# A change to a kernel

A Trainium2 kernel in Tile. Each change is traced through the code before it is run; then its result is given, and at the end why.

## The inputs

From the reference program:

~~~python
D_MODEL = 1024
BATCH = 1
SEQ = 1024
DEPTH = 1
CHUNK = 64
Q_BLOCK = 128
SB_HEADS = 16
SB_HEAD_DIM = D_MODEL // SB_HEADS
SB_WIDTH = SB_HEADS * SB_HEAD_DIM
CONV_WIDTH = D_MODEL
CONV_K = 3
N_BRANCH = 2
FFN_HIDDEN = -(-8 * D_MODEL // (3 * 256)) * 256
IN_WIDTH = 3 * SB_WIDTH + 3 * CONV_WIDTH + N_BRANCH * D_MODEL
EPS = 1e-6
kernel_name = "stickbreak_shortconv_griffin_adaln_block"
_drawn_inputs = setup_inputs
def setup_inputs(seed: int = 0) -> dict:
    key = jax.random.key(seed)
    ks = jax.random.split(key, 18)
    f32 = jnp.float32
    def nrm(k, shape, fan_in):
        return jax.random.normal(k, shape, f32) * (fan_in ** -0.5)
    def gain(k, shape):
        return 1.0 + 0.02 * jax.random.normal(k, shape, f32)
    return {
        "x": jax.random.normal(ks[0], (BATCH, SEQ, D_MODEL), f32),
        "c": jax.random.normal(ks[1], (BATCH, D_MODEL), f32),
        "ada_w": nrm(ks[2], (DEPTH, D_MODEL, 6 * D_MODEL), D_MODEL),
        "ada_b": 0.02 * jax.random.normal(ks[3], (DEPTH, 6 * D_MODEL), f32),
        "ln1_g": gain(ks[4], (DEPTH, D_MODEL)),
        "w_in": nrm(ks[5], (DEPTH, D_MODEL, IN_WIDTH), D_MODEL),
        "q_norm_g": gain(ks[6], (DEPTH, SB_HEAD_DIM)),
        "k_norm_g": gain(ks[7], (DEPTH, SB_HEAD_DIM)),
        "conv_w": nrm(ks[8], (DEPTH, CONV_K, CONV_WIDTH), CONV_K),
        "w_branch_a": nrm(ks[9], (DEPTH, SB_WIDTH, D_MODEL), SB_WIDTH),
        "w_branch_b": nrm(ks[10], (DEPTH, CONV_WIDTH, D_MODEL), CONV_WIDTH),
        "w_out": nrm(ks[11], (DEPTH, D_MODEL, D_MODEL), D_MODEL),
        "ln2_g": gain(ks[12], (DEPTH, D_MODEL)),
        "w_ffn_gate": nrm(ks[13], (DEPTH, D_MODEL, FFN_HIDDEN), D_MODEL),
        "w_ffn_up": nrm(ks[14], (DEPTH, D_MODEL, FFN_HIDDEN), D_MODEL),
        "w_ffn_down": nrm(ks[15], (DEPTH, FFN_HIDDEN, D_MODEL), FFN_HIDDEN),
    }
def setup_inputs(seed=0):
    import zlib
    import numpy as np
    out = dict(_drawn_inputs(seed))
    spreads = {}
    factors = {'ln1_g': 2.738, 'q_norm_g': 8.0, 'k_norm_g': 8.0, 'ln2_g': 5.273}
    for name, (base, spread) in spreads.items():
        noise = np.random.default_rng([zlib.crc32(name.encode()), seed]).standard_normal(out[name].shape)
        drawn = base * np.exp(spread * noise) if base else spread * noise
        out[name] = __import__('jax').numpy.asarray(drawn.astype(out[name].dtype))
    for name, factor in factors.items():
        out[name] = (out[name] * factor).astype(out[name].dtype)
    return out
~~~

## The kernel

This version passes the check below. Parts that the changes do not touch are left out, as marked.

~~~python
from contextlib import ExitStack
import numpy as np
import concourse.bass as bass
import concourse.tile as tile
from concourse import mybir
from concourse.masks import make_identity
F32 = mybir.dt.float32
F32R = mybir.dt.float32r
AF = mybir.ActivationFunctionType
ALU = mybir.AluOpType
AX = mybir.AxisListType
PSUM = bass.MemoryType.PSUM
DRAM = bass.MemoryType.DRAM
P = 128
T = 1024
D = 1024
KT = D // P
H = 16
DH = 64
HID = 2816
NWARM = 8
SECS = (2, 4, 3, 5)
NH = HID // P
EPS = 1e-6
def block_kernel(tc, x, x_t, cols, ada_1, ada_2, ada_row, w_qkv, w_cg, w_a, w_b, w_o, w_g, w_u, w_d, out):
    nc = tc.nc
    st = ExitStack()
    const = st.enter_context(tc.tile_pool(name="const", bufs=1, reuse_waits="tile"))
    bigp = st.enter_context(tc.tile_pool(name="bigp", bufs=1, reuse_waits="tile"))
    drp = st.enter_context(tc.tile_pool(name="drp", bufs=1, space=DRAM))
    uid = [0]
    def nm(s):
        uid[0] += 1
        return f"{s}_{uid[0]}"
    def big():
        return bigp.tile([P, KT, 512], F32R, tag="big", bufs=4, name=nm("big"))
    wps = [None, 0, 0]
    def open_w(name, nraw, n):
        es = ExitStack()
        wps[:] = [es.enter_context(tc.tile_pool(name=name, bufs=1, reuse_waits="tile")), nraw, n]
        return es
    def load_w(src):
        wp, nraw, bufs = wps
        raw = wp.tile([P, 1024], F32, tag="raw", bufs=nraw, name=nm("raw"))
        nc.sync.dma_start(raw, src)
        hi = wp.tile([P, 1024], F32R, tag="whi", bufs=bufs, name=nm("whi"))
        lo = wp.tile([P, 1024], F32R, tag="wlo", bufs=bufs, name=nm("wlo"))
        nc.scalar.activation(hi, raw, AF.Copy)
        nc.vector.tensor_tensor(out=lo, in0=raw, in1=hi.bitcast(F32), op=ALU.subtract)
        return hi, lo
    d_q = [drp.tile([KT, P, T], F32, name=f"d_q{e}") for e in range(2)]
    d_k = [drp.tile([KT, P, T], F32, name=f"d_k{e}") for e in range(2)]
    d_v = drp.tile([H, P, KT, P], F32, name="d_v")
    d_yb = [[drp.tile([P, KT, 512], F32, name=f"d_yb{e}{n}") for n in range(2)] for e in range(2)]
    d_ya = [[drp.tile([P, KT, 512], F32, name=f"d_ya{e}{n}") for n in range(2)] for e in range(2)]
    d_sga = drp.tile([KT, P, T], F32, name="d_sga")
    d_sgb = drp.tile([KT, P, T], F32, name="d_sgb")
    d_mb = drp.tile([KT, P, T], F32, name="d_mb")
    d_g = [drp.tile([P, D], F32, name=f"d_g{e}") for e in range(2)]
    d_x1 = drp.tile([KT, P, D], F32, name="d_x1")
    dm = const.tile([P, D], F32, name="dm")
    nc.gpsimd.memset(dm, 0.0)
    ident = dm[:, D - P:]
    make_identity(nc, ident)
    ones = const.tile([P, P], F32, name="ones")
    nc.vector.memset(ones, 1.0)
    nhalf = const.tile([P, 8], F32, name="nhalf")
    nc.vector.memset(nhalf, -0.5)
    cst = const.tile([P, 82], F32, name="cst")
# ... lines 70 to 73 left out
    qgc, kgc = cst[:, 80:81], cst[:, 81:82]
    nc.vector.tensor_scalar(out=qgc, in0=qgc, scalar1=0.125, scalar2=None, op0=ALU.mult)
    mod = const.tile([P, 4, 8], F32, name="mod")
    rqs = ExitStack()
    rqp = rqs.enter_context(tc.tile_pool(name="rqp", bufs=1, side="right", reuse_waits="tile"))
    rq = rqp.tile([P, 2, 8, H], F32, name="rq")
    def rstd_of(ss, scale, pool, w, r=None, eng=nc.gpsimd):
        m = pool.tile([P, 8], F32, tag="rs_m", bufs=3, name=nm("rs_m"))
        if r is None:
            r = pool.tile([P, 8], F32, tag="rs_r", bufs=3, name=nm("rs_r"))[:, :w]
        eng.tensor_scalar(out=m[:, :w], in0=ss, scalar1=scale, scalar2=EPS, op0=ALU.mult, op1=ALU.add)
        nc.gpsimd.tensor_tensor(out=r, in0=m[:, :w], in1=nhalf[:, :w], op=ALU.pow)
        return r
    psA = ExitStack()
    pps = psA.enter_context(tc.tile_pool(name="psA", bufs=1, space=PSUM, reuse_waits="tile"))
    def ps_pj():
        return pps.tile([P, 512], F32, tag="pj", bufs=5, name=nm("pj"))
    def ps_tr():
        return pps.tile([P, 512], F32, tag="tr", bufs=2, name=nm("tr"))
    def ps_md():
        return pps.tile([P, 512], F32, tag="md", bufs=1, name=nm("md"))
    sw = open_w("wpa", 3, 6)
    def in_order(i0):
        prev = {}
        for i in nc.cur_bb.bb.instructions[i0:]:
            if i.engine in prev:
                tc.add_manual_dep(i, prev[i.engine].name,
                                  mybir.DependencyInfo(mybir.DependencyClass.NoSync, mybir.DependencyReason.DATA),
                                  reason="in_order")
            prev[i.engine] = i
    i0 = len(nc.cur_bb.bb.instructions)
    s1 = ExitStack()
    sp = s1.enter_context(tc.tile_pool(name="start", bufs=1, reuse_waits="tile"))
    csig = const.tile([P, 8], F32, name="csig")
    nc.scalar.activation(csig, ct, AF.Sigmoid)
    ca = const.tile([P, 8], F32, name="ca")
    nc.vector.tensor_tensor(out=ca, in0=ct, in1=csig, op=ALU.mult)
    xt = sp.tile([P, KT, T], F32, name="xt")
    sqb = bigp.tile([P, 4, T], F32, tag="big", bufs=4, name=nm("sqb"))
    adb = bigp.tile([P, 2, KT, 256], F32, tag="big", bufs=4, name=nm("adb"))
    for k in range(KT):
        nc.sync.dma_start(xt[:, k, :], x_t[k])
    wq = []
    MC0, MC, MS, NS1, NM = 3, 2, 4, 2, 2
    ads = []
    def load_ada(e):
        ad = adb[:, e] if e < 2 else sp.tile([P, KT, 256], F32, tag="ada", bufs=3, name=nm("ada"))
        nc.sync.dma_start(ad, ada_1[e])
        ads.append(ad)
    def load_wq(qt):
        wp, nraw, bufs = wps
        raw = wp.tile([P, 1024], F32, tag="raw", bufs=nraw, name=nm("raw"))
        nc.sync.dma_start(raw, w_qkv[0, qt])
        hi = wp.tile([P, 1024], F32R, tag="whi", bufs=bufs, name=nm("whi"))
        lo = wp.tile([P, 1024], F32R, tag="wlo", bufs=bufs, name=nm("wlo"))
        wraw.append(raw)
        wq.append((hi, lo))
    wraw = []
    def split_wq(k):
        cs = slice(k % 2 * 512, k % 2 * 512 + 512)
        hi, lo = wq[k // 2]
        nc.scalar.activation(hi[:, cs], wraw[k // 2][:, cs], AF.Copy)
        nc.gpsimd.tensor_tensor(out=lo[:, cs], in0=wraw[k // 2][:, cs], in1=hi[:, cs].bitcast(F32), op=ALU.subtract)
# ... lines 137 to 140 left out
    a1 = const.tile([P, 8], F32, name="a1")
    def mod_sums(e):
        ad = ads[e]
        acc = sp.tile([P, 256], F32, tag="acc", bufs=2, name=nm("acc"))
        accs[e] = acc
        nc.vector.tensor_scalar(out=acc, in0=ad[:, 0, :], scalar1=ca[:, 0:1], scalar2=None, op0=ALU.mult)
        yield
        for k in range(1, KT):
            nc.vector.scalar_tensor_tensor(out=acc, in0=ad[:, k, :], scalar=ca[:, k:k + 1], in1=acc,
                                           op0=ALU.mult, op1=ALU.add)
            yield
    accs = {}
    def mod_end(e):
        acc = accs.pop(e)
        ps = ps_md()
        for j in range(2):
            nc.tensor.matmul(ps[:, j:j + 1], acc[:, j * P:(j + 1) * P], ones[:, 0:1], start=True, stop=True)
        nc.vector.tensor_tensor(out=mod[:, 0:2, e], in0=ps[:, :2], in1=acol[:, 0:2, e], op=ALU.add)
        nc.vector.scalar_tensor_tensor(out=a1[:, e:e + 1], in0=mod[:, 1, e:e + 1], scalar=1.0,
                                       in1=ln1[:, e:e + 1], op0=ALU.add, op1=ALU.mult)
# ... lines 161 to 179 left out
    def bcast(n):
        for i in range(4):
            nc.tensor.matmul(rsp[n][:, i * P:(i + 1) * P], rts[n][:, i:i + 1].broadcast_to([P, P]), ident,
                             start=True, stop=True)
    rs = sp.tile([P, T], F32, name="rs")
    hh = [big() for n in range(2)]
    hl = [big() for n in range(2)]
    def mod_cols(m, acc, k0, kn):
        ps = ps_md()
        for j in range(kn):
            nc.tensor.matmul(ps[:, j:j + 1], acc[:, j * P:(j + 1) * P], ones[:, 0:1], start=True, stop=True)
        nc.vector.tensor_tensor(out=mod[:, m, k0:k0 + kn], in0=ps[:, :kn], in1=acol[:, m, k0:k0 + kn], op=ALU.add)
    def norm_x(k, n):
        src = xt[:, k, n * 512:(n + 1) * 512]
        nc.vector.tensor_tensor(out=src, in0=src, in1=rs[:, n * 512:(n + 1) * 512] if k else rsp[n], op=ALU.mult)
    def make_h(k, n):
        src = xt[:, k, n * 512:(n + 1) * 512]
        nc.scalar.activation(src, src, AF.Identity, scale=a1[:, k:k + 1], bias=mod[:, 0, k:k + 1])
        nc.scalar.activation(hh[n][:, k, :], src, AF.Copy)
        nc.gpsimd.tensor_tensor(out=hl[n][:, k, :], in0=src, in1=hh[n][:, k, :].bitcast(F32), op=ALU.subtract)
    def mm_tok(ps, i, w, k0, k1, parts=(0, 1, 2)):
        n, t0 = i // 4, (i % 4) * P
        for k in range(k0, k1):
            wh = w[k // 2][0][:, (k % 2) * 512:(k % 2) * 512 + 512]
            wl = w[k // 2][1][:, (k % 2) * 512:(k % 2) * 512 + 512]
            sh = hh[n][:, k, t0:t0 + P]
            sl = hl[n][:, k, t0:t0 + P]
            for q, (a, b) in enumerate(((sh, wh), (sh, wl), (sl, wh))):
                if q in parts:
                    nc.tensor.matmul(ps, a, b, start=(k == 0 and q == 0), stop=(k == KT - 1 and q == 2))
    NPRE = 7
    for _ in ms0:
        pass
    def sums(k):
        ms = mod_sums(k)
        for j in range(8):
            next(ms)
            if j in (3, 5):
                norm_x(k, j // 4)
            yield
# ... lines 220 to 229 left out
    for n in range(2):
        nc.scalar.activation(rs[:, n * 512:(n + 1) * 512], rsp[n], AF.Copy)
    make_h(0, 1)
    NPRE = 7
    pss = [ps_pj() for i in range(5)] + [ps_tr() for i in range(2)]
    def real(k, i0, i1):
        for parts in ((0,), (1,), (2,)):
            for i in range(i0, i1):
                mm_tok(pss[i], i, wq, k, k + 1, parts)
    for _ in ms:
        pass
    for k in range(KT - 1):
        if k + 2 < KT:
            ms = sums(k + 2)
            for j in range(MS):
                next(ms)
        mc = MC if k else MC0
        real(k, 0, mc)
        split_wq(k + 1)
# ... lines 249 to 252 left out
        for _ in ms:
            pass
        if k + 4 < KT:
            load_ada(k + 4)
            if k % 2 == 0:
                load_wq(k // 2 + 2)
    in_order(i0)
    s1.close()
    s2 = ExitStack()
    ap = s2.enter_context(tc.tile_pool(name="pha", bufs=1, reuse_waits="tile"))
    def mods_later():
        for sec in SECS:
            acc = ap.tile([P, D], F32, tag="macc", bufs=2, name=nm("macc"))
            for k in range(8):
                ad = ap.tile([P, D], F32, tag="mada", bufs=2, name=nm("mada"))
                nc.scalar.dma_start(ad, ada_2[SECS.index(sec), k])
                if k == 0:
                    nc.vector.tensor_scalar(out=acc, in0=ad, scalar1=ca[:, k:k + 1], scalar2=None, op0=ALU.mult)
                else:
                    nc.vector.scalar_tensor_tensor(out=acc, in0=ad, scalar=ca[:, k:k + 1], in1=acc,
                                                   op0=ALU.mult, op1=ALU.add)
                yield
            yield
            yield
            if sec in (3, 4):
                mod_cols(sec - 1, acc, 0, 8)
            else:
                e = 0 if sec == 2 else 1
                gb_ = ap.tile([P, D], F32, tag="mgb", bufs=1, name=nm("mgb"))
                nc.scalar.dma_start(gb_, ada_row[e:e + 1, :].broadcast_to([P, D]))
                for n in range(2):
                    ps = ps_md()
                    nc.tensor.matmul(ps, ones, acc[:, n * 512:(n + 1) * 512], start=True, stop=True)
                    nc.vector.tensor_tensor(out=gb_[:, n * 512:(n + 1) * 512], in0=ps,
                                            in1=gb_[:, n * 512:(n + 1) * 512], op=ALU.add)
                nc.scalar.dma_start(d_g[e], gb_)
            yield
    ml = mods_later()
    def finish_qk(ps, i, ch, is_k):
        sq = ap.tile([P, 512], F32, tag="qsq", bufs=2, name=nm("qsq"))
        nc.scalar.activation(sq, ps, AF.Square)
        ss = ap.tile([P, 8], F32, tag="qss", bufs=3, name=nm("qss"))
        nc.vector.tensor_reduce(out=ss, in_=sq.rearrange("p (h d) -> p h d", d=DH), op=ALU.add, axis=AX.X)
        qn = ap.tile([P, 512], F32, tag="qn", bufs=3, name=nm("qn"))
        if is_k:
            r = rstd_of(ss, 1.0 / DH, ap, 8)
            nc.vector.tensor_tensor(out=qn.rearrange("p (h d) -> p h d", d=DH),
                                    in0=ps.rearrange("p (h d) -> p h d", d=DH),
                                    in1=r.unsqueeze(2).broadcast_to([P, 8, DH]), op=ALU.mult)
        else:
            nc.scalar.activation(qn, ps, AF.Copy)
            rstd_of(ss, 1.0 / DH, ap, 8, rq[:, 0, i, 8 * ch:8 * ch + 8])
            nc.gpsimd.tensor_scalar(out=rq[:, 1, i, 8 * ch:8 * ch + 8], in0=rq[:, 0, i, 8 * ch:8 * ch + 8],
                                    scalar1=-1.0, scalar2=None, op0=ALU.mult)
        yield
        tr = ps_tr()
        for j in range(4):
            nc.tensor.transpose(tr[:, j * P:(j + 1) * P], qn[:, j * P:(j + 1) * P], ident)
        g = kgc if is_k else qgc
        dst = d_k if is_k else d_q
        hi = ap.tile([P, 512], F32R, tag="qhi", bufs=3, name=nm("qhi"))
        lo = ap.tile([P, 512], F32R, tag="qlo", bufs=3, name=nm("qlo"))
        nc.scalar.activation(hi, tr, AF.Identity, scale=g)
        nc.vector.scalar_tensor_tensor(out=lo, in0=tr, scalar=g, in1=hi.bitcast(F32), op0=ALU.mult, op1=ALU.subtract)
        for e, t in ((0, hi), (1, lo)):
            nc.scalar.dma_start(dst[e][4 * ch:4 * ch + 4, :, i * P:(i + 1) * P].rearrange("j p t -> p j t"),
                                t.rearrange("p (j t) -> p j t", j=4).bitcast(F32))
    def finish_v(ps, i, ch):
        vs = ap.tile([P, 8, P], F32R, tag="vs", bufs=2, name=nm("vs"))
        pv = ps.rearrange("p (h d) -> p h d", d=DH)
        nc.scalar.activation(vs[:, :, :DH], pv, AF.Copy)
        nc.vector.tensor_tensor(out=vs[:, :, DH:], in0=pv, in1=vs[:, :, :DH].bitcast(F32), op=ALU.subtract)
        nc.scalar.dma_start(d_v[8 * ch:8 * ch + 8, :, i, :].rearrange("h p d -> p h d"), vs.bitcast(F32))
    tails = []
    for cc in range(6):
        kind, ch = cc // 2, cc % 2
        w = wq if cc == 0 else [load_w(w_qkv[cc, j]) for j in range(4)]
        for i in ((5, 6, 0, 1, 2, 3, 4, 7) if cc == 0 else range(8)):
            if cc == 0 and i < NPRE:
                ps = pss[i]
                mm_tok(ps, i, w, 7, 8)
            else:
                ps = ps_pj()
                mm_tok(ps, i, w, 0, 8)
            while len(tails) >= 2:
                next(tails.pop(0), None)
            if kind < 2:
                tails.append(finish_qk(ps, i, ch, kind == 1))
                next(tails[-1])
            else:
                finish_v(ps, i, ch)
            if cc > 0:
                next(ml, None)
    for tl in tails:
        next(tl, None)
    for _ in ml:
        pass
    s2.close()
    sw.close()
    psA.close()
    psB = ExitStack()
    pps = psB.enter_context(tc.tile_pool(name="psB", bufs=1, space=PSUM, reuse_waits="tile"))
    sw = open_w("wpb", 2, 3)
    fpool = ExitStack()
    fp = fpool.enter_context(tc.tile_pool(name="phf", bufs=1, reuse_waits="tile"))
    fqpool = ExitStack()
    fq = fqpool.enter_context(tc.tile_pool(name="phg", bufs=1, reuse_waits="tile"))
    s3 = ExitStack()
    bp = s3.enter_context(tc.tile_pool(name="phb", bufs=1, reuse_waits="tile"))
    NPT = 3
    pts = [bp.tile([P, D + 1], F32, name=f"pt{j}") for j in range(NPT)]
    for pt in pts:
        nc.gpsimd.memset(pt[:, D:D + 1], 0.0)
    def att_load(h):
        pr, e0 = h // 2, (h % 2) * DH
        if e0 == 0:
            skl = bp.tile([P, T], F32R, tag="skl", bufs=1, name=nm("skl"))
            nc.sync.dma_start(skl.bitcast(F32), d_k[1][pr])
            hd["skl"] = skl
        sqt = bp.tile([P, T], F32R, tag="sq", bufs=2, name=nm("sqt"))
        skh = bp.tile([P, T], F32R, tag="skh", bufs=2, name=nm("skh"))
        vt = bp.tile([P, KT, P], F32R, tag="vt", bufs=2, name=nm("vt"))
        for e in range(2):
            r0 = e * DH if e0 == 0 else DH - e * DH
            nc.sync.dma_start(sqt[r0:r0 + DH].bitcast(F32), d_q[e][pr, e0:e0 + DH, :])
            nc.sync.dma_start(skh[e * DH:(e + 1) * DH].bitcast(F32), d_k[0][pr, e0:e0 + DH, :])
        nc.sync.dma_start(vt.bitcast(F32), d_v[h])
        hd[h] = (sqt, skh, hd["skl"], vt)
    hd = {}
    ats = {}
    sgs = {}
    def att_scores(h, i):
        e0 = (h % 2) * DH
        sqt, skh, skl, _ = hd[h]
        n = (i + 1) * P
        off = D - n
        pt = pts[(h * 8 + i) % NPT]
        sg = bp.tile([P, D], F32, tag="sg", bufs=NSG, name=nm("sg"))
        sgs[h, i] = sg
        for s0 in range(0, n, 512):
            m = min(512, n - s0)
            z = pps.tile([P, 512], F32, tag="z", bufs=NZ, name=nm("z"))
            nc.tensor.matmul(z[:, :m], sqt[:, i * P:(i + 1) * P], skh[:, s0:s0 + m], start=True, stop=False)
            nc.tensor.matmul(z[:, :m], sqt[e0:e0 + DH, i * P:(i + 1) * P], skl[e0:e0 + DH, s0:s0 + m], start=False, stop=True)
            nc.scalar.activation(pt[:, off + s0:off + s0 + m], z[:, :m], AF.Sigmoid, scale=rq[:, 1, i, h:h + 1])
            nc.scalar.activation(sg[:, s0:s0 + m], z[:, :m], AF.Sigmoid, scale=rq[:, 0, i, h:h + 1])
            if s0 + m < n:
                yield m / 512 * 0.43
        rev = slice(D - 1, off - 1 if off else None, -1)
        nc.vector.tensor_tensor_scan(out=pt[:, rev], data0=pt[:, rev], data1=dm[:, rev], initial=0.0,
# ... lines 403 to 405 left out
    def att_trans(h, i):
        sg = sgs.pop((h, i))
        for b0 in range(0, i + 1, 4):
            nb = min(4, i + 1 - b0)
            key = (h, i // 2, b0 // 4)
            if key not in ats:
                ats[key] = (bp.tile([P, 4, 256], F32R, tag="ath", bufs=3, name=nm("ath")),
                            bp.tile([P, 4, 256], F32R, tag="atl", bufs=3, name=nm("atl")))
            th, tl = ats[key]
            tr = pps.tile([P, 512], F32, tag="tr", bufs=NTR, name=nm("tr"))
# ... lines 416 to 423 left out
    def att_av(h, g):
        pr, e0 = h // 2, (h % 2) * DH
        vt = hd[h][3]
        o = pps.tile([P, 256], F32, tag="o", bufs=1, name=nm("o"))
# ... lines 428 to 432 left out
        tmp = bp.tile([DH, 256], F32, tag="otmp", bufs=1, name=nm("otmp"))
        yv = bp.tile([DH, 256], F32, tag="oy", bufs=2, name=nm("oy"))
        yh = bp.tile([DH, 256], F32R, tag="oyh", bufs=1, name=nm("oyh"))
        yl = bp.tile([DH, 256], F32R, tag="oyl", bufs=1, name=nm("oyl"))
# ... lines 437 to 444 left out
    NZ, NTR, NPJ, DAV, KQ = 3, 2, 2, 2, 2
    NSG = 2
# ... lines 447 to 461 left out
    def ps_f():
        return pps.tile([P, 512], F32, tag="pj", bufs=NPJ, name=nm("pj"))
    def mm_ch(ps, w, ah, al, k0=0, k1=KT):
        wh = w[0].rearrange("p (k m) -> p k m", k=KT)
        wl = w[1].rearrange("p (k m) -> p k m", k=KT)
        for k in range(k0, k1):
            nc.tensor.matmul(ps, wh[:, k, :], ah[:, k, :], start=(k == 0), stop=False)
            nc.tensor.matmul(ps, wh[:, k, :], al[:, k, :], start=False, stop=False)
            nc.tensor.matmul(ps, wl[:, k, :], ah[:, k, :], start=False, stop=(k == KT - 1))
    def fillers():
        for m in range(KT):
            u = fq.tile([P, T + 2], F32, tag="u", bufs=1, name=nm("u"))
# ... lines 474 to 476 left out
            for n in range(2):
                ps = ps_f()
                for kk in range(0, KT, KQ):
                    if kk:
                        yield 0.65 * KQ
                    mm_ch(ps, w, hh[n], hl[n], kk, kk + KQ)
                cs_ = fq.tile([P, 512], F32, tag="cc", bufs=2, name=nm("cc"))
                nc.scalar.activation(cs_, ps, AF.Copy)
                cs.append(cs_)
                yield 0.65 * KQ
            w = load_w(w_cg[2, m])
            for n in range(2):
                ps = ps_f()
                for kk in range(0, KT, KQ):
                    if kk:
                        yield 0.65 * KQ
                    mm_ch(ps, w, hh[n], hl[n], kk, kk + KQ)
                nc.vector.tensor_tensor(out=u[:, 2 + n * 512:514 + n * 512], in0=ps, in1=cs[n], op=ALU.mult)
                yield 0.65 * KQ
            w = load_w(w_cg[0, m])
            for n in range(2):
                y = fp.tile([P, 512], F32, tag="st", bufs=3, name=nm("cy"))
                s = n * 512
                nc.gpsimd.tensor_scalar(out=y, in0=u[:, s + 2:s + 514], scalar1=cw[:, m, 2:3], scalar2=None, op0=ALU.mult)
                nc.vector.scalar_tensor_tensor(out=y, in0=u[:, s + 1:s + 513], scalar=cw[:, m, 1:2], in1=y, op0=ALU.mult, op1=ALU.add)
                nc.vector.scalar_tensor_tensor(out=y, in0=u[:, s:s + 512], scalar=cw[:, m, 0:1], in1=y, op0=ALU.mult, op1=ALU.add)
                ps = ps_f()
                for kk in range(0, KT, KQ):
                    if kk:
                        yield 0.65 * KQ
                    mm_ch(ps, w, hh[n], hl[n], kk, kk + KQ)
                yb = y
                nc.vector.tensor_tensor(out=yb, in0=ps, in1=y, op=ALU.mult)
                yh = fq.tile([P, 512], F32R, tag="ybh", bufs=2, name=nm("ybh"))
                yl = fq.tile([P, 512], F32R, tag="ybl", bufs=2, name=nm("ybl"))
                nc.scalar.activation(yh, yb, AF.Copy)
                nc.gpsimd.tensor_tensor(out=yl, in0=yb, in1=yh.bitcast(F32), op=ALU.subtract)
                nc.scalar.dma_start(d_yb[0][n][:, m, :], yh.bitcast(F32))
                nc.scalar.dma_start(d_yb[1][n][:, m, :], yl.bitcast(F32))
                yield 0.65 * KQ
        for sec, dst in ((4, d_sgb), (3, d_sga)):
            for m in range(KT):
                w = load_w(w_cg[sec, m])
                for n in range(2):
                    ps = ps_f()
                    for kk in range(0, KT, KQ):
                        if kk:
                            yield 0.65 * KQ
                        mm_ch(ps, w, hh[n], hl[n], kk, kk + KQ)
                    s = fp.tile([P, 512], F32, tag="st", bufs=3, name=nm("sgo"))
                    nc.scalar.activation(s, ps, AF.Sigmoid)
                    nc.scalar.dma_start(dst[m, :, n * 512:(n + 1) * 512], s)
                    yield 0.65 * KQ
        yh, yl = [], []
        for n in range(2):
            yh.append(big())
            nc.sync.dma_start(yh[n].bitcast(F32), d_yb[0][n])
            yl.append(big())
            nc.sync.dma_start(yl[n].bitcast(F32), d_yb[1][n])
        for m in range(KT):
            w = load_w(w_b[m])
            for n in range(2):
                sb = fp.tile([P, 512], F32, tag="sgi", bufs=2, name=nm("sgi"))
                nc.sync.dma_start(sb, d_sgb[m, :, n * 512:(n + 1) * 512])
                ps = ps_f()
                for kk in range(0, KT, KQ):
                    if kk:
                        yield 0.65 * KQ
                    mm_ch(ps, w, yh[n], yl[n], kk, kk + KQ)
                mb = fp.tile([P, 512], F32, tag="st", bufs=3, name=nm("mb"))
                nc.vector.tensor_tensor(out=mb, in0=ps, in1=sb, op=ALU.mult)
                nc.scalar.dma_start(d_mb[m, :, n * 512:(n + 1) * 512], mb)
                yield 0.65 * KQ
    FILL = 6 * 16 * 5.2
    ATT = sum((i + 1) * 0.2175 + (i % 2) * (i + 1) * 0.22 for i in range(8)) * H
    fl = fillers()
    ta = tf = 0.0
    ratio = (FILL - 40.0) / ATT
    for ca_ in attention():
        ta += ca_
        while tf < ta * ratio:
            d_ = next(fl, None)
            if d_ is None:
                tf = 1e9
                break
            tf += d_
    for _ in fl:
        pass
    s3.close()
    rqs.close()
    fqpool.close()
    swx = ExitStack()
    wx = swx.enter_context(tc.tile_pool(name="wpx", bufs=1, side="right", reuse_waits="tile"))
    w_pre = []
    def preload_wo():
        for j in range(2):
            raw = wx.tile([P, 1024], F32, tag="raw", bufs=1, name=nm("raw"))
            cn = 1024 - 512 * j
            nc.sync.dma_start(raw[:, :cn], w_o[0, j, :, :cn])
            for k in range(2 - j):
                hi = wx.tile([P, 512], F32R, tag="whi", bufs=3, name=nm("whi"))
                lo = wx.tile([P, 512], F32R, tag="wlo", bufs=3, name=nm("wlo"))
                nc.scalar.activation(hi, raw[:, k * 512:(k + 1) * 512], AF.Copy)
                nc.vector.tensor_tensor(out=lo, in0=raw[:, k * 512:(k + 1) * 512], in1=hi.bitcast(F32), op=ALU.subtract)
                w_pre.append((hi, lo))
    s4 = ExitStack()
    cp = s4.enter_context(tc.tile_pool(name="phc", bufs=1, reuse_waits="tile"))
    yah = [cp.tile([P, KT, 512], F32R, name=f"yah{n}") for n in range(2)]
    yal = [cp.tile([P, KT, 512], F32R, name=f"yal{n}") for n in range(2)]
    for n in range(2):
        for k in range(KT):
            nc.sync.dma_start(yah[n][:, k, :].bitcast(F32), d_ya[0][n][:, k, :])
            nc.sync.dma_start(yal[n][:, k, :].bitcast(F32), d_ya[1][n][:, k, :])
    mh, mlo = [None] * 2, [None] * 2
    for m in range(KT):
# ... lines 592 to 594 left out
        for n in range(2):
            sa = fp.tile([P, 512], F32, tag="sgi", bufs=2, name=nm("sgi"))
            nc.sync.dma_start(sa, d_sga[m, :, n * 512:(n + 1) * 512])
            mb = fp.tile([P, 512], F32, tag="st", bufs=3, name=nm("mb"))
# ... lines 599 to 613 left out
    pps = psD.enter_context(tc.tile_pool(name="psD", bufs=1, space=PSUM, reuse_waits="tile"))
    sw = ExitStack()
    wp = sw.enter_context(tc.tile_pool(name="wpd", bufs=1, reuse_waits="tile"))
    s6 = ExitStack()
    dp = s6.enter_context(tc.tile_pool(name="phd", bufs=1, reuse_waits="tile"))
    def bank():
        return pps.tile([P, 512], F32, tag="e", bufs=8, name=nm("e"))
    def load_raw(src):
        raw = wp.tile([P, 1024], F32, tag="raw", bufs=3, name=nm("raw"))
        nc.sync.dma_start(raw, src)
        return raw
    def split(src):
        hi = wp.tile([P, 512], F32R, tag="whi", bufs=9, name=nm("whi"))
        lo = wp.tile([P, 512], F32R, tag="wlo", bufs=9, name=nm("wlo"))
        nc.scalar.activation(hi, src, AF.Copy)
        nc.vector.tensor_tensor(out=lo, in0=src, in1=hi.bitcast(F32), op=ALU.subtract)
        return hi, lo
    g1b = dp.tile([P, D], F32, name="g1b")
    nc.scalar.dma_start(g1b, d_g[0])
    a2 = const.tile([P, 8], F32, name="a2")
    nc.vector.scalar_tensor_tensor(out=a2, in0=mod[:, 3, :], scalar=1.0, in1=ln2, op0=ALU.add, op1=ALU.mult)
    def split_big(dh, dl, src):
        for k in range(0, 4, 2):
            nc.scalar.activation(dh[:, k:k + 2], src[:, k:k + 2], AF.Copy)
            nc.vector.tensor_tensor(out=dl[:, k:k + 2], in0=src[:, k:k + 2], in1=dh[:, k:k + 2].bitcast(F32),
                                    op=ALU.subtract)
# ... lines 640 to 657 left out
    tails = []
    for ch in range(2):
# ... lines 660 to 663 left out
        if ch == 1:
            swx.close()
            s5 = ExitStack()
            hp = s5.enter_context(tc.tile_pool(name="phh", bufs=1, side="right", reuse_waits="tile"))
            h2t = {q: hp.tile([P, 4, 512], F32, name=f"h2b{q}") for q in ("01", "11", "t2", "00", "10")}
# ... lines 669 to 671 left out
        for i in range(8):
            n, t0 = i // 4, (i % 4) * P
            xi = dp.tile([P, 512], F32, tag="xr", bufs=3, name=nm("xr"))
            nc.scalar.dma_start(xi, x[i * P:(i + 1) * P, cs])
            ps = bank()
            for k in range(KT):
                nc.tensor.matmul(ps, mh[n][:, k, t0:t0 + P], w[k][0], start=(k == 0), stop=False)
                nc.tensor.matmul(ps, mh[n][:, k, t0:t0 + P], w[k][1], start=False, stop=False)
                nc.tensor.matmul(ps, mlo[n][:, k, t0:t0 + P], w[k][0], start=False, stop=(k == KT - 1))
            tm = dp.tile([P, 512], F32, tag="tm", bufs=2, name=nm("tm"))
            nc.vector.tensor_tensor(out=tm, in0=ps, in1=g1b[:, cs], op=ALU.mult)
# ... lines 683 to 686 left out
            x1 = dp.tile([P, D], F32, tag="x1", bufs=2, name=nm("x1"))
# ... lines 688 to 690 left out
            ss = dp.tile([P, 1], F32, tag="ss", bufs=3, name=nm("ss"))
            xn = dp.tile([P, D], F32, tag="xn", bufs=2, name=nm("xn"))
            nc.scalar.activation(xn, x1, AF.Square, accum_out=ss)
            r = rstd_of(ss, 1.0 / D, dp, 1)
            nc.vector.tensor_scalar(out=xn, in0=x1, scalar1=r[:, 0:1], scalar2=None, op0=ALU.mult)
            if tails:
                norm2_tail(*tails.pop())
            tails.append((i, xn))
            if i == 5:
                bh, bl = big(), big()
                for e in range(2):
                    split_big(bh[:, 4 * e:4 * e + 4], bl[:, 4 * e:4 * e + 4], h2b[e][0])
    rh = [bh[:, 0:4], bh[:, 4:8], None, None, None, None, None]
    rl = [bl[:, 0:4], bl[:, 4:8], None, None, None, None, None]
    NJ = NH // 2
    def prod(ps, w, q):
        wh = w[0].rearrange("p (k m) -> p k m", k=4)
        wl = w[1].rearrange("p (k m) -> p k m", k=4)
        for k in range(4):
            nc.tensor.matmul(ps, wh[:, k, :], rh[q][:, k, :], start=(k == 0), stop=False)
            nc.tensor.matmul(ps, wh[:, k, :], rl[q][:, k, :], start=False, stop=False)
            nc.tensor.matmul(ps, wl[:, k, :], rh[q][:, k, :], start=False, stop=(k == 3))
    pre = {}
    for key, src in (((0, 0), w_g), ((0, 1), w_u), ((1, 0), w_g)):
        raw = load_raw(src[key[0]])
        ps = bank()
        prod(ps, split(raw[:, :512]), 0)
        p2 = bank()
        prod(p2, split(raw[:, 512:]), 1)
        if tails:
            norm2_tail(*tails.pop())
        pre[key] = (ps, p2)
    def wsum(j, e, src, eng):
        raw = load_raw(src[j])
        a11, a12 = raw[:, :512], raw[:, 512:]
        if (j, e) in pre:
            p1, p2 = pre[j, e]
        else:
            p1, p2 = bank(), bank()
            prod(p1, split(a11), 0)
            prod(p2, split(a12), 1)
        raw2 = load_raw(src[j + NJ])
        a21, a22 = raw2[:, :512], raw2[:, 512:]
        if (j, e) == (0, 0):
            s1, s2, s3, s4 = a21, wp.tile([P, 512], F32, name="s2"), a11, a12
        else:
            s1, s2, s3, s4 = (cp.tile([P, 512], F32, tag=f"ws{q}", bufs=1, name=nm("ws")) for q in range(4))
        tt(eng, s3, a11, a21, ALU.subtract)
        tt(eng, s2, a22, s3, ALU.subtract)
        tt(eng, s1, a21, a22, ALU.add)
        tt(eng, s4, a12, s2, ALU.subtract)
        return p1, p2, s1, s2, s3, s4, a22
    def tt(eng, out, a, b, op):
        eng.tensor_tensor(out=out, in0=a, in1=b, op=op)
    first = wsum(0, 0, w_g, nc.vector)
    s6.close()
    s6 = ExitStack()
    ep = s6.enter_context(tc.tile_pool(name="phe", bufs=1, reuse_waits="tile"))
    th, tl = big(), big()
    rh[4], rh[5], rl[4], rl[5] = th[:, 4:8], th[:, 0:4], tl[:, 4:8], tl[:, 0:4]
    for q in (6, 2, 3):
        rh[q] = ep.tile([P, 4, 512], F32R, name=f"rh{q}")
        rl[q] = ep.tile([P, 4, 512], F32R, name=f"rl{q}")
    split_big(rh[5], rl[5], t2f)
    split_big(rh[4], rl[4], h2b[0][1])
    nc.gpsimd.tensor_tensor(out=h2b[0][0], in0=t2f, in1=h2b[0][0], op=ALU.subtract)
    split_big(rh[2], rl[2], h2b[1][1])
    split_big(rh[6], rl[6], h2b[0][0])
    nc.vector.tensor_tensor(out=h2b[1][0], in0=h2b[1][0], in1=t2f, op=ALU.subtract)
    split_big(rh[3], rl[3], h2b[1][0])
    s5.close()
    s7 = ExitStack()
    cp = s7.enter_context(tc.tile_pool(name="phc2", bufs=1, side="right", reuse_waits="tile"))
    def ct(tag, bufs):
        return cp.tile([P, 512], F32, tag=tag, bufs=bufs, name=nm(tag))
    def strassen(j, e, src):
        p1, p2, s1, s2, s3, s4, a22 = first if (j, e) == (0, 0) else wsum(j, e, src, nc.gpsimd)
        c11, c21, c12, c22 = (ct(f"c{q}{e}", 1) for q in range(4))
        nc.scalar.activation(c11, p1, AF.Copy)
        p6 = bank()
        prod(p6, split(s2), 5)
        tt(nc.vector, c21, p6, c11, ALU.add)
        tt(nc.vector, c11, p2, c11, ALU.add)
        p5 = bank()
        prod(p5, split(s1), 4)
        tt(nc.vector, c12, p5, c21, ALU.add)
        p7 = bank()
        prod(p7, split(s3), 6)
        tt(nc.vector, c22, p7, c12, ALU.add)
        tt(nc.vector, c21, p7, c21, ALU.add)
        p3 = bank()
        prod(p3, split(s4), 2)
        tt(nc.vector, c12, p3, c12, ALU.add)
        p4 = bank()
# ... lines 785 to 787 left out
    d_f = {(q, j): drp.tile([P, 1024], F32, name=f"d_f{q}_{j}") for q in range(7) for j in range(NJ)}
    def put_f(q, j, src):
        fs = cp.tile([P, 2, 512], F32R, tag="fs", bufs=3, name=nm("fs"))
        nc.scalar.activation(fs[:, 0], src, AF.Copy)
        tt(nc.vector, fs[:, 1], src, fs[:, 0].bitcast(F32), ALU.subtract)
        (nc.gpsimd if j == NJ - 1 else nc.scalar).dma_start(d_f[q, j], fs.rearrange("p a t -> p (a t)").bitcast(F32))
# ... lines 794 to 817 left out
    e2 = s8.enter_context(tc.tile_pool(name="phe2", bufs=1, reuse_waits="tile"))
    wd = [bigp.tile([P, 4, 1024], F32, tag="big", bufs=4, name=nm("wd")) for n in range(4)]
    wd = [w_[:, n, :] for w_ in wd for n in range(4)] + [e2.tile([P, 1024], F32, name=nm("wdx")) for n in range(2 * NJ - 16)]
    def get_f(q, j):
        f = e2.tile([P, 2, 512], F32R, tag="f", bufs=6, name=nm("f"))
        last_f[0] = nc.sync.dma_start(f.rearrange("p a t -> p (a t)").bitcast(F32), d_f[q, j])
        return f
    last_f = [None]
    ftiles = {}
    def load_wd(ht, ch):
        cs = slice(ch * 512, ch * 512 + 512)
        nc.sync.dma_start(wd[ht][:, cs], w_d[ht * P:(ht + 1) * P, cs])
# ... lines 830 to 833 left out
    g2b = e2.tile([P, D], F32, name="g2b")
    u2t = [e2.tile([P, 512], F32, name=f"u2t{t}") for t in range(4)]
    vt = [e2.tile([P, 512], F32, name=f"vt{t}") for t in range(4)]
    def down(ps, q, rhs, last=False):
        def mm(t, j, f, w):
            sh, sl = f[:, 0, t * P:(t + 1) * P], f[:, 1, t * P:(t + 1) * P]
            nc.tensor.matmul(ps[t], sh, w[0], start=(j == 0), stop=False)
            nc.tensor.matmul(ps[t], sh, w[1], start=False, stop=False)
            nc.tensor.matmul(ps[t], sl, w[0], start=False, stop=(j == NJ - 1))
        held = []
# ... lines 844 to 857 left out
    def finish(src, add, n, t, ch):
        cs = slice(ch * 512, ch * 512 + 512)
        i = 4 * n + t
        xo = e2.tile([P, 512], F32, tag="xo", bufs=2, name=nm("xo"))
        nc.sync.dma_start(xo, d_x1[i, :, cs])
        o = e2.tile([P, 512], F32, tag="o", bufs=2, name=nm("o"))
        tt(nc.vector, o, src, add, ALU.add)
        tt(nc.vector, o, o, g2b[:, cs], ALU.mult)
        tt(nc.gpsimd, o, o, xo, ALU.add)
        nc.sync.dma_start(out[i * P:(i + 1) * P, cs], o)
# ... lines 868 to 878 left out
    def r_t2(j):
        t2 = e2.tile([P, 512], F32, tag="t2", bufs=2, name=nm("t2"))
        tt(nc.gpsimd, R0[j][:, c1], R0[j][:, c1], R0[j][:, c0], ALU.subtract)
        tt(nc.gpsimd, t2, R1[j][:, c1], R0[j][:, c1], ALU.subtract)
        tt(nc.vector, R0[j][:, c0], t2, R0[j][:, c0], ALU.subtract)
        tt(nc.vector, R1[j][:, c0], R1[j][:, c0], t2, ALU.subtract)
        return t2
    p3 = [e2.tile([P, 512], F32, name=f"p3{t}") for t in range(4)]
# ... lines 887 to 905 left out
    for t in range(4):
        xo = e2.tile([P, 512], F32, tag="xo", bufs=2, name=nm("xo"))
# ... lines 908 to 919 left out
def kernel(x, c, ada_w, ada_b, ln1_g, w_in, q_norm_g, k_norm_g, conv_w,
           w_branch_a, w_branch_b, w_out, ln2_g, w_ffn_gate, w_ffn_up, w_ffn_down):
    import concourse.bacc as bacc
    from concourse.bass_utils import run_bass_kernel_spmd
    def cc(a):
        return np.ascontiguousarray(np.asarray(a))
    def tcols(w):
        return cc(np.asarray(w).reshape(KT, P, -1, P).transpose(2, 1, 0, 3).reshape(-1, P, KT * P))
    def rows(w):
        return cc(np.asarray(w).reshape(4, 2, P, -1, 512).transpose(3, 0, 2, 1, 4).reshape(-1, 4, P, 1024))
# ... lines 930 to 933 left out
    consts = np.concatenate([
# ... lines 935 to 937 left out
        np.tile(np.asarray(q_norm_g)[0], 2).reshape(P, 1), np.tile(np.asarray(k_norm_g)[0], 2).reshape(P, 1)], axis=1)
# ... lines 939 to 956 left out
    for n, a in arrays.items():
        aps[n] = nc.dram_tensor(n, a.shape, mybir.dt.from_np(a.dtype), kind="ExternalInput").ap()
    aps["out"] = nc.dram_tensor("out", (T, D), F32, kind="ExternalOutput").ap()
# ... lines 960 to 964 left out
~~~

## The check

Each version is built for the chip and then run in the instruction-level simulator with its race detector on. The run must end, and the outputs must be finite and agree with the reference within bounds. A version can fail by a data race, a semaphore race, a deadlock, NaN or inf, wrong values, a read of memory that it has not written, or a refusal by the build. The simulator fills memory that was never written with NaN and refuses most reads of bytes that still belong to an earlier tile. Tile gives a tile its slot at its first write; tiles of one tag take their slots in the order in which the code first writes them, while other ready work may be reordered; a deadlock over slots is found when the kernel is built.

## Change 1, to the kernel above

~~~diff
--- before.py
+++ after.py
@@ -58,6 +58,7 @@
     d_mb = drp.tile([KT, P, T], F32, name="d_mb")
     d_g = [drp.tile([P, D], F32, name=f"d_g{e}") for e in range(2)]
     d_x1 = drp.tile([KT, P, D], F32, name="d_x1")
+    d_t = {q: drp.tile([P, 2, 4, 512], F32, name=f"d_t{q}") for q in (5, 4, 6, 3)}
     dm = const.tile([P, D], F32, name="dm")
     nc.gpsimd.memset(dm, 0.0)
     ident = dm[:, D - P:]
@@ -84,6 +85,15 @@
         eng.tensor_scalar(out=m[:, :w], in0=ss, scalar1=scale, scalar2=EPS, op0=ALU.mult, op1=ALU.add)
         nc.gpsimd.tensor_tensor(out=r, in0=m[:, :w], in1=nhalf[:, :w], op=ALU.pow)
         return r
+    def half_prod(ps, w, fh, fl):
+        wh = w[0].rearrange("p (k m) -> p k m", k=4)
+        wl = w[1].rearrange("p (k m) -> p k m", k=4)
+        for k in range(4):
+            nc.tensor.matmul(ps, wh[:, k, :], fh[:, k, :], start=(k == 0), stop=False)
+            nc.tensor.matmul(ps, wh[:, k, :], fl[:, k, :], start=False, stop=False)
+            nc.tensor.matmul(ps, wl[:, k, :], fh[:, k, :], start=False, stop=(k == 3))
+    def tt(eng, out, a, b, op):
+        eng.tensor_tensor(out=out, in0=a, in1=b, op=op)
     psA = ExitStack()
     pps = psA.enter_context(tc.tile_pool(name="psA", bufs=1, space=PSUM, reuse_waits="tile"))
     def ps_pj():
@@ -260,11 +270,26 @@
     s1.close()
     s2 = ExitStack()
     ap = s2.enter_context(tc.tile_pool(name="pha", bufs=1, reuse_waits="tile"))
+    s2b = ExitStack()
+    mp = s2b.enter_context(tc.tile_pool(name="phm", bufs=1, side="right", reuse_waits="tile"))
+    def side_work(a, b):
+        while True:
+            done = 0
+            for g, n in ((a, 2), (b, 1)):
+                for j in range(n):
+                    try:
+                        next(g)
+                    except StopIteration:
+                        done += 1
+                        break
+                    yield
+            if done == 2:
+                return
     def mods_later():
         for sec in SECS:
-            acc = ap.tile([P, D], F32, tag="macc", bufs=2, name=nm("macc"))
+            acc = mp.tile([P, D], F32, tag="macc", bufs=2, name=nm("macc"))
             for k in range(8):
-                ad = ap.tile([P, D], F32, tag="mada", bufs=2, name=nm("mada"))
+                ad = mp.tile([P, D], F32, tag="mada", bufs=2, name=nm("mada"))
                 nc.scalar.dma_start(ad, ada_2[SECS.index(sec), k])
                 if k == 0:
                     nc.vector.tensor_scalar(out=acc, in0=ad, scalar1=ca[:, k:k + 1], scalar2=None, op0=ALU.mult)
@@ -278,7 +303,7 @@
                 mod_cols(sec - 1, acc, 0, 8)
             else:
                 e = 0 if sec == 2 else 1
-                gb_ = ap.tile([P, D], F32, tag="mgb", bufs=1, name=nm("mgb"))
+                gb_ = mp.tile([P, D], F32, tag="mgb", bufs=1, name=nm("mgb"))
                 nc.scalar.dma_start(gb_, ada_row[e:e + 1, :].broadcast_to([P, D]))
                 for n in range(2):
                     ps = ps_md()
@@ -287,7 +312,27 @@
                                             in1=gb_[:, n * 512:(n + 1) * 512], op=ALU.add)
                 nc.scalar.dma_start(d_g[e], gb_)
             yield
-    ml = mods_later()
+    def factors():
+        for j in range(4):
+            b = [[mp.tile([P, 512], F32, tag=f"tb{e}{n}", bufs=1, name=nm("tb")) for n in range(2)] for e in range(2)]
+            for e in range(2):
+                for n in range(2):
+                    tt(nc.gpsimd, b[e][n], hh[n][:, 4 * e + j, :].bitcast(F32), hl[n][:, 4 * e + j, :].bitcast(F32), ALU.add)
+                yield
+            tt(nc.gpsimd, b[0][1], b[0][1], b[0][0], ALU.subtract)
+            tt(nc.gpsimd, b[1][1], b[1][1], b[0][1], ALU.subtract)
+            yield
+            tt(nc.gpsimd, b[0][0], b[1][1], b[0][0], ALU.subtract)
+            tt(nc.gpsimd, b[1][0], b[1][0], b[1][1], ALU.subtract)
+            yield
+            for q, t in ((5, b[1][1]), (4, b[0][1]), (6, b[0][0]), (3, b[1][0])):
+                ts = mp.tile([P, 2, 512], F32R, tag="ts", bufs=2, name=nm("ts"))
+                nc.scalar.activation(ts[:, 0], t, AF.Copy)
+                tt(nc.vector, ts[:, 1], t, ts[:, 0].bitcast(F32), ALU.subtract)
+                nc.scalar.dma_start(d_t[q][:, :, j, :], ts.bitcast(F32))
+                if q in (4, 3):
+                    yield
+    ml = side_work(mods_later(), factors())
     def finish_qk(ps, i, ch, is_k):
         sq = ap.tile([P, 512], F32, tag="qsq", bufs=2, name=nm("qsq"))
         nc.scalar.activation(sq, ps, AF.Square)
@@ -323,7 +368,8 @@
         nc.scalar.activation(vs[:, :, :DH], pv, AF.Copy)
         nc.vector.tensor_tensor(out=vs[:, :, DH:], in0=pv, in1=vs[:, :, :DH].bitcast(F32), op=ALU.subtract)
         nc.scalar.dma_start(d_v[8 * ch:8 * ch + 8, :, i, :].rearrange("h p d -> p h d"), vs.bitcast(F32))
-    tails = []
+    GR = 2
+    tails, nml = [], 0
     for cc in range(6):
         kind, ch = cc // 2, cc % 2
         w = wq if cc == 0 else [load_w(w_qkv[cc, j]) for j in range(4)]
@@ -342,14 +388,89 @@
             else:
                 finish_v(ps, i, ch)
             if cc > 0:
-                next(ml, None)
+                while nml < 70 / 36 * ((cc - 1) * 8 + i + 1):
+                    nml += 1
+                    next(ml, None)
+            if (cc, i) == (5, 4):
+                for _ in ml:
+                    pass
+                s2b.close()
+                gws = ExitStack()
+                gw = gws.enter_context(tc.tile_pool(name="wpg", bufs=1, side="right", reuse_waits="tile"))
     for tl in tails:
         next(tl, None)
-    for _ in ml:
-        pass
     s2.close()
     sw.close()
     psA.close()
+    psG = ExitStack()
+    pps = psG.enter_context(tc.tile_pool(name="psG", bufs=1, space=PSUM, reuse_waits="tile"))
+    sg_ = ExitStack()
+    gp = sg_.enter_context(tc.tile_pool(name="phg1", bufs=1, reuse_waits="tile"))
+    def g_bank():
+        return pps.tile([P, 512], F32, tag="e", bufs=8, name=nm("e"))
+    def g_raw(src):
+        raw = gw.tile([P, 1024], F32, tag="raw", bufs=GR, name=nm("raw"))
+        nc.sync.dma_start(raw, src)
+        return raw
+    def g_split(src):
+        hi = gw.tile([P, 512], F32R, tag="whi", bufs=8, name=nm("whi"))
+        lo = gw.tile([P, 512], F32R, tag="wlo", bufs=8, name=nm("wlo"))
+        nc.scalar.activation(hi, src, AF.Copy)
+        tt(nc.vector, lo, src, hi.bitcast(F32), ALU.subtract)
+        return hi, lo
+    ft = {q: gp.tile([P, 2, 4, 512], F32R, name=f"ft{q}") for q in (5, 4, 6, 3)}
+    fac = {0: (hh[0][:, 0:4], hl[0][:, 0:4]), 1: (hh[0][:, 4:8], hl[0][:, 4:8]), 2: (hh[1][:, 4:8], hl[1][:, 4:8])}
+    for q, t in ft.items():
+        fac[q] = (t[:, 0], t[:, 1])
+    def g_prod(w, q):
+        ps = g_bank()
+        half_prod(ps, w, *fac[q])
+        return ps
+    gates = [(sec, dst, j) for sec, dst in ((4, d_sgb), (3, d_sga)) for j in range(4)]
+    pre = {}
+    def first_two(g):
+        sec, _, j = gates[g]
+        raw = g_raw(w_cg[sec, j])
+        pre[g] = (g_prod(g_split(raw[:, :512]), 0), g_prod(g_split(raw[:, 512:]), 1), raw)
+    for g in range(GR):
+        first_two(g)
+    for q, t in ft.items():
+        nc.sync.dma_start(t.bitcast(F32), d_t[q])
+    for g, (sec, dst, j) in enumerate(gates):
+        if g not in pre:
+            first_two(g)
+        p1, p2, raw = pre.pop(g)
+        raw2 = g_raw(w_cg[sec, j + 4])
+        a11, a12, a21, a22 = raw[:, :512], raw[:, 512:], raw2[:, :512], raw2[:, 512:]
+        s1, s2_, s3, s4 = (gp.tile([P, 512], F32, tag=f"ws{q}", bufs=1, name=nm("ws")) for q in range(4))
+        tt(nc.gpsimd, s3, a11, a21, ALU.subtract)
+        tt(nc.gpsimd, s2_, a22, s3, ALU.subtract)
+        tt(nc.gpsimd, s1, a21, a22, ALU.add)
+        tt(nc.gpsimd, s4, a12, s2_, ALU.subtract)
+        c11, c21, c12, c22 = (gp.tile([P, 512], F32, tag=f"c{q}", bufs=2, name=nm("c")) for q in range(4))
+        def put(c, m, n):
+            nc.scalar.activation(c, c, AF.Sigmoid)
+            nc.scalar.dma_start(dst[m, :, n * 512:(n + 1) * 512], c)
+        nc.scalar.activation(c11, p1, AF.Copy)
+        p6 = g_prod(g_split(s2_), 5)
+        tt(nc.vector, c21, p6, c11, ALU.add)
+        tt(nc.vector, c11, p2, c11, ALU.add)
+        put(c11, j, 0)
+        p5 = g_prod(g_split(s1), 4)
+        tt(nc.vector, c12, p5, c21, ALU.add)
+        p7 = g_prod(g_split(s3), 6)
+        tt(nc.vector, c22, p7, c12, ALU.add)
+        put(c22, j + 4, 1)
+        tt(nc.vector, c21, p7, c21, ALU.add)
+        p3 = g_prod(g_split(s4), 2)
+        tt(nc.vector, c12, p3, c12, ALU.add)
+        put(c12, j, 1)
+        p4 = g_prod(g_split(a22), 3)
+        tt(nc.vector, c21, p4, c21, ALU.add)
+        put(c21, j + 4, 0)
+    sg_.close()
+    gws.close()
+    psG.close()
     psB = ExitStack()
     pps = psB.enter_context(tc.tile_pool(name="psB", bufs=1, space=PSUM, reuse_waits="tile"))
     sw = open_w("wpb", 2, 3)
@@ -359,7 +480,7 @@
     fq = fqpool.enter_context(tc.tile_pool(name="phg", bufs=1, reuse_waits="tile"))
     s3 = ExitStack()
     bp = s3.enter_context(tc.tile_pool(name="phb", bufs=1, reuse_waits="tile"))
-    NPT = 3
+    NPT = 2
     pts = [bp.tile([P, D + 1], F32, name=f"pt{j}") for j in range(NPT)]
     for pt in pts:
         nc.gpsimd.memset(pt[:, D:D + 1], 0.0)
@@ -514,19 +635,6 @@
                 nc.scalar.dma_start(d_yb[0][n][:, m, :], yh.bitcast(F32))
                 nc.scalar.dma_start(d_yb[1][n][:, m, :], yl.bitcast(F32))
                 yield 0.65 * KQ
-        for sec, dst in ((4, d_sgb), (3, d_sga)):
-            for m in range(KT):
-                w = load_w(w_cg[sec, m])
-                for n in range(2):
-                    ps = ps_f()
-                    for kk in range(0, KT, KQ):
-                        if kk:
-                            yield 0.65 * KQ
-                        mm_ch(ps, w, hh[n], hl[n], kk, kk + KQ)
-                    s = fp.tile([P, 512], F32, tag="st", bufs=3, name=nm("sgo"))
-                    nc.scalar.activation(s, ps, AF.Sigmoid)
-                    nc.scalar.dma_start(dst[m, :, n * 512:(n + 1) * 512], s)
-                    yield 0.65 * KQ
         yh, yl = [], []
         for n in range(2):
             yh.append(big())
@@ -547,7 +655,7 @@
                 nc.vector.tensor_tensor(out=mb, in0=ps, in1=sb, op=ALU.mult)
                 nc.scalar.dma_start(d_mb[m, :, n * 512:(n + 1) * 512], mb)
                 yield 0.65 * KQ
-    FILL = 6 * 16 * 5.2
+    FILL = 4 * 16 * 5.2
     ATT = sum((i + 1) * 0.2175 + (i % 2) * (i + 1) * 0.22 for i in range(8)) * H
     fl = fillers()
     ta = tf = 0.0
@@ -704,12 +812,7 @@
     rl = [bl[:, 0:4], bl[:, 4:8], None, None, None, None, None]
     NJ = NH // 2
     def prod(ps, w, q):
-        wh = w[0].rearrange("p (k m) -> p k m", k=4)
-        wl = w[1].rearrange("p (k m) -> p k m", k=4)
-        for k in range(4):
-            nc.tensor.matmul(ps, wh[:, k, :], rh[q][:, k, :], start=(k == 0), stop=False)
-            nc.tensor.matmul(ps, wh[:, k, :], rl[q][:, k, :], start=False, stop=False)
-            nc.tensor.matmul(ps, wl[:, k, :], rh[q][:, k, :], start=False, stop=(k == 3))
+        half_prod(ps, w, rh[q], rl[q])
     pre = {}
     for key, src in (((0, 0), w_g), ((0, 1), w_u), ((1, 0), w_g)):
         raw = load_raw(src[key[0]])
@@ -740,8 +843,6 @@
         tt(eng, s1, a21, a22, ALU.add)
         tt(eng, s4, a12, s2, ALU.subtract)
         return p1, p2, s1, s2, s3, s4, a22
-    def tt(eng, out, a, b, op):
-        eng.tensor_tensor(out=out, in0=a, in1=b, op=op)
     first = wsum(0, 0, w_g, nc.vector)
     s6.close()
     s6 = ExitStack()
~~~

### Trace

1. Hunks in the diff's order.
- DRAM: four tiles `d_t[q]`, [P, 2, 4, 512] F32, q in (5, 4, 6, 3).
- `half_prod` and `tt` are defined early.
- `side_work`, and pool `phm` (`mp`, right side). Tags `macc`, `mada`, `mgb` move there from `pha`.
- `factors()`: tags `tb{e}{n}` (1 buffer each) and `ts` (2); it reads `hh`, `hl` and writes `d_t`.
- Main loop: `GR = 2`, counter `nml`, and at `(cc, i) == (5, 4)` `phm` closes and `wpg` (`gw`) opens.
- New phase: PSUM pool `psG` (tag `e`, 8 banks), pool `phg1` (`ft`, `ws`, `c`), and `gw` tags `raw` (GR buffers), `whi`, `wlo` (8 each). It writes `d_sgb`, `d_sga`.
- `NPT` goes from 3 to 2; the gate sections leave `fillers`; FILL shrinks.
- `prod` delegates to `half_prod`; the later `tt` definition goes.

2. Is the product algebra right? Let B11 be `hh[0][:, 0:4]`, B21 `hh[0][:, 4:8]`, B12 and B22 the same slices of `hh[1]`.
- `factors` gives b01 = B12-B11, b11 = B22-b01, b00 = b11-B11 = B22-B12, and b10 = B21-b11. They are stored under q = 4, 5, 6 and 3.
- Weights: s3 = a11-a21, s2_ = a22-s3, s1 = a21+a22, s4 = a12-s2_.
- c21 = p1+p6, then c11 = p1+p2, c12 = p5+c21, c22 = p7+c12, c21 += p7, c12 += p3, c21 += p4.
- These are the Winograd sums, with p4's factor negated, so adding it is right.
- Destinations (j,0), (j+4,1), (j,1), (j+4,0) cover m = 0..7 and both n. The values agree.

3. Do the `side_work` trips finish before `phm` closes? `mods_later` yields 11 times for each of four sections, 44 in all; `factors` yields 6 times for each j, 24 in all. At cc=1, i=0 the bound is 1.94, so two calls run. At cc=5, i=3 it is 70, above the 68 yields. The drain `for _ in ml` at (5, 4) comes before `s2b.close()`. Finished generators only yield through `next(ml, None)`. This closes.

4. Who writes `d_t` before `ft` reads it? For each j, `nc.scalar.dma_start(d_t[q][:, :, j, :], ts.bitcast(F32))` covers j = 0..3, all 2x512 columns, both halves of `ts` being written first. The loads `nc.sync.dma_start(t.bitcast(F32), d_t[q])` follow in program order on tracked DRAM tiles. Every byte has a writer.

5. Are the operands legal? GpSimd's new operations use only SBUF tiles (`b`, `hh`, `hl`, `raw`, `ws`); it may not touch PSUM, and none of these are PSUM. The PSUM readers are VectorE and ScalarE. Vector adds such as `tt(nc.vector, c21, p6, c11, ALU.add)` have one PSUM input, within the limit the Trainium skill's PSUM page gives. Each matmul writes 512 fp32 columns, one bank.

6. Does space hold at (5, 4), where `wpa`, `pha` and `wpg` coexist?
- `bigp` 65536; `wpa` 12288+49152 = 61440.
- `pha` 4096 + 6144*3 + 8192 plus about 288 for small tiles = 31008.
- `wpg` 2*4096 + 16*2048 = 40960; `rqp` 1024.
- Visible constants are about 5 KiB.

The total is near 205,200 bytes against about 208 KiB, over 7 KiB spare. `phg1` later needs 65536+8192+16384 = 90112, with `wpa` and `pha` gone: about 203 KB. PSUM: `psA` closes before `psG` takes 8 banks, and `psG` closes before `psB`. No refusal appears.

7. Do the PSUM slots turn over? `first_two(0)` and `first_two(1)` use e0 to e3. For g=0, p6, p5, p7, p3 use e4 to e7 and p4 reuses e0, whose reader `nc.scalar.activation(c11, p1, AF.Copy)` does not depend on p4. The bank tag by itself has no cycle.

8. Do the `raw` slots turn over? The tag is `gw.tile([P, 1024], F32, tag="raw", bufs=GR, ...)` with `GR = 2`, so two slots.
- `for g in range(GR): first_two(g)` loads raw0 (w_cg[4, 0]) into the first slot and raw1 (w_cg[4, 1]) into the second. Both are kept: `pre[g] = (..., ..., raw)`.
- g=0: `p1, p2, raw = pre.pop(g)`, and then `raw2 = g_raw(w_cg[sec, j + 4])` is the third first-write on the tag. Its DMA needs raw0 or raw1 freed.
- Last accesses of raw0: `tt(nc.gpsimd, s3, a11, a21, ALU.subtract)` with a11 in raw0 and a21 in raw2; and `tt(nc.gpsimd, s4, a12, s2_, ALU.subtract)`, where s2_ needs a22 in raw2.
- So raw0 is released only after raw2 is loaded, and raw2 is loaded only after a slot is released.

9. Could raw1 be released instead? Its remaining accessors are the g=1 subtractions, `a11`/`a12` against the next `raw2`, w_cg[4, 5]. That tile is first written after the g=0 `raw2`, since tiles of one tag are first written in code order. So raw1 waits further down the same chain. Could Python's `pre.pop` free it? No: the release depends on all accessors, not on the name. Could reordering help? No: a subtraction needs the data of raw2, and no third slot exists on `raw`. The pool `wpg` has no other tile under that tag. The cycle is closed.

10. `NPT = 2`: `pts[(h * 8 + i) % NPT]` alternates two tiles that the tracker orders; the decisive lines of `att_scores` and `attention` are partly left out, so nothing is concluded from it. The removed gate block in `fillers` left `d_sgb` and `d_sga` with the new writers `put`, ahead of their reads. `prod` is the same three matmuls.

11. Ranking: the algebra, DRAM writers, operand rules and space give no fault. The `raw` tag holds two live tiles when a third is required; raw0's release needs that third tile's data, and raw1 waits further down the same chain. This does not depend on timing and is met when slots are assigned at build. The forecast is a deadlock over slots, found by the build at the first `raw2`.

Verdict before the run: it deadlocks (chance of passing: 3 in 100).

### Result

The version deadlocked.

~~~text
DeadlockException: Deadlock detected!
Tile raw_503_2830 (needed by I-2831, InstDMACopy from kernel.py::413) is waiting for a slot of tag 'raw' of pool 'wpg' (bufs=2); all of that tag's slots are held by raw_489_2754, raw_496_2790.
If the tiles on a line above must be live at the same time, raise bufs= for their tag or give some of them another tag.
  line 1061, in kernel: with tile.TileContext(nc, schedule_with_timeline_sim=True) as tc:
~~~

## Trying a fix

Step 8 found it: raw_489 and raw_496 are raw0 and raw1, filling both slots (bufs=2) of 'raw' in 'wpg'; raw_503 is the first raw2. A repair must leave raw2 a slot; prefetching GR - 1 pairs does so without more SBUF where step 6 found little spare.

~~~diff
--- before.py
+++ after.py
@@ -433,5 +433,5 @@
         raw = g_raw(w_cg[sec, j])
         pre[g] = (g_prod(g_split(raw[:, :512]), 0), g_prod(g_split(raw[:, 512:]), 1), raw)
-    for g in range(GR):
+    for g in range(GR - 1):
         first_two(g)
     for q, t in ft.items():
~~~

At g=0 only raw0 is live, so raw2 takes the second slot. At g=1 the existing `if g not in pre` loads raw1 after the subtractions release raw0; its raw2 follows `g_split(a22)` of g=0. Later groups repeat this, with at most two live tiles. PSUM demand falls by two early banks and SBUF is unchanged. The remaining risk is a hidden fault: the SBUF peak, or `NPT = 2` beside left-out attention lines. Chance of passing: 80 in 100.

The patched version passed the check.

The pass confirms that one raw tile fewer in the prologue opens the slot cycle, and that nothing behind it fails this check; the patched version was not run on a chip. The patch cures the fault. It gives up the second early pair of products, loaded ahead of the `d_t` loads. Another place is `pre`: as `wsum` does, keep the two products and load the raw tile again.

## Why change 1 failed

A tag has `bufs` slots, and a tile gives its slot back after all of its accessors; both rules are Tile's. Where no kept tile can go before further tiles of the tag, written after the kept ones, are live, a prologue may therefore keep at most `bufs` minus those further tiles.

Before the change the gate sections took their weights through `load_w`, where the raw tile ends with its own split. The kernel's `w_g`/`w_u` product phase also prefetches, but `pre[key] = (ps, p2)` keeps PSUM tiles, and `wsum` loads the raw tile again.

On a chip. The build stops while the instructions are being ordered, so no program exists and nothing reaches a chip.

The trace in hindsight. Steps 8 and 9 decided it.

One sentence of step 9 is false as written: "The pool `wpg` has no other tile under that tag". Later `first_two` and `raw2` calls use the tag too. They come later in order, so the cycle stands.

Step 6's total rests on the visible constants. The patched version has the same SBUF tiles and passes, so the space suffices. The algebra of step 2 and the `d_t` writers of step 4 stand in it too. Step 7's order of banks holds for the failing version: with one early pair, the seven products of g=0 take seven of the eight banks and none has to be reused. Step 10's open point on `NPT = 2` is settled for this check by the pass.

To carry over. When a change prefetches tiles of one tag and keeps them for a later stage, and no kept tile's last reader can run before further tiles of the tag, written after the kept ones, are live, count the kept tiles plus those further ones, and compare that with `bufs`.
